# A change to a kernel

A Trainium2 kernel in Tile. Each change is traced through the code before it is run; then its result is given, and at the end why.

## The inputs

From the reference program:

~~~python
D_MODEL = 1024
BATCH = 1
SEQ = 1024
DEPTH = 2
CHUNK = 64
N_A = max(1, DEPTH // 2)
N_B = DEPTH - N_A
GDN_HEADS = 8
GDN_HEAD_DIM = 128
GDN_WIDTH = GDN_HEADS * GDN_HEAD_DIM
CONV_WIDTH = 4
SB_HEADS = 16
SB_HEAD_DIM = 64
SB_WIDTH = SB_HEADS * SB_HEAD_DIM
Q_BLOCK = 128
EPS = 1e-6
kernel_name = "yoco_gdn_stickbreaking_trunk"
_drawn_inputs = setup_inputs
def setup_inputs(seed: int = 0) -> dict:
    key = jax.random.key(seed)
    ks = jax.random.split(key, 24)
    D = D_MODEL
    nrm = lambda k, shape, s: jax.random.normal(k, shape, jnp.float32) * s
    dt = jnp.exp(jax.random.uniform(ks[8], (N_A, GDN_HEADS), minval=np.log(1e-3), maxval=np.log(1e-1)))
    return {
        "x": nrm(ks[0], (BATCH, SEQ, D), 1.0),
        "c": nrm(ks[1], (BATCH, D), 1.0),
        "norm_g": 1.0 + nrm(ks[2], (DEPTH, D), 0.02),
        "w_ada": nrm(ks[3], (DEPTH, D, 3 * D), 0.5 * D ** -0.5),
        "b_ada": nrm(ks[4], (DEPTH, 3 * D), 0.02),
        "w_in_a": nrm(ks[5], (N_A, D, 4 * GDN_WIDTH + 2 * GDN_HEADS), D ** -0.5),
        "conv_w_a": nrm(ks[6], (N_A, CONV_WIDTH, 3 * GDN_WIDTH), CONV_WIDTH ** -0.5),
        "a_log_a": jnp.log(jax.random.uniform(ks[7], (N_A, GDN_HEADS), minval=1.0, maxval=16.0)),
        "dt_bias_a": dt + jnp.log(-jnp.expm1(-dt)),
        "o_gain_a": 1.0 + nrm(ks[9], (N_A, GDN_HEAD_DIM), 0.02),
        "w_out_a": nrm(ks[10], (N_A, GDN_WIDTH, D), GDN_WIDTH ** -0.5),
        "kv_norm_g": 1.0 + nrm(ks[11], (D,), 0.02),
        "w_ada_kv": nrm(ks[12], (D, 2 * D), 0.5 * D ** -0.5),
        "b_ada_kv": nrm(ks[13], (2 * D,), 0.02),
        "w_kv": nrm(ks[14], (D, 2 * SB_WIDTH), D ** -0.5),
        "k_gain": 1.0 + nrm(ks[15], (SB_HEAD_DIM,), 0.02),
        "w_in_b": nrm(ks[16], (N_B, D, 2 * SB_WIDTH), D ** -0.5),
        "q_gain_b": 1.0 + nrm(ks[17], (N_B, SB_HEAD_DIM), 0.02),
        "w_out_b": nrm(ks[18], (N_B, SB_WIDTH, D), SB_WIDTH ** -0.5),
    }
def setup_inputs(seed=0):
    import zlib
    import numpy as np
    out = dict(_drawn_inputs(seed))
    spreads = {}
    factors = {'norm_g': 7.725,
     'b_ada': 2.929,
     'o_gain_a': 8.0,
     'kv_norm_g': 8.0,
     'b_ada_kv': 8.0,
     'k_gain': 8.0,
     'q_gain_b': 8.0}
    for name, (base, spread) in spreads.items():
        noise = np.random.default_rng([zlib.crc32(name.encode()), seed]).standard_normal(out[name].shape)
        drawn = base * np.exp(spread * noise) if base else spread * noise
        out[name] = __import__('jax').numpy.asarray(drawn.astype(out[name].dtype))
    for name, factor in factors.items():
        out[name] = (out[name] * factor).astype(out[name].dtype)
    return out
~~~

## The kernel

This version passes the check below. Parts that the changes do not touch are left out, as marked.

~~~python
from contextlib import ExitStack
import concourse.bass as bass
import concourse.tile as tile
from concourse import mybir
from concourse.masks import make_identity
from concourse._compat import with_exitstack
F32 = mybir.dt.float32
F32R = mybir.dt.float32r
I32 = mybir.dt.int32
AF = mybir.ActivationFunctionType
ALU = mybir.AluOpType
AX = mybir.AxisListType
PSUM = bass.MemoryType.PSUM
# ... lines 14 to 40 left out
):
    nc = tc.nc
    V, S, G, PE = nc.vector, nc.scalar, nc.gpsimd, nc.tensor
    dma = nc.sync.dma_start
    P = 128
    T = x.shape[1]
    D = x.shape[2]
    NT = T // P
    ND = D // P
    HA = 8
    NC = T // P
    NPB = 8
    HD = 64
    TH = T // 512
    xd = x[0]
    od = out[0]
    const = ctx.enter_context(tc.tile_pool(name="const", bufs=1, side="left"))
    wp = ctx.enter_context(tc.tile_pool(name="wp", bufs=2, side="left"))
    dr = ctx.enter_context(tc.tile_pool(name="dr", bufs=1, space=DRAM))
    pj_pool = ctx.enter_context(tc.tile_pool(name="pj", bufs=2, space=PSUM))
# ... lines 61 to 65 left out
    G.affine_select(out=tri, in_=ones, pattern=[[1, P]], base=0, channel_multiplier=-1,
                    compare_op=ALU.is_ge, fill=0.0)
    mske = const.tile([P, P], F32, name="mske")
    G.memset(mske, 0.0)
    G.affine_select(out=mske, in_=mske, pattern=[[1, P]], base=0, channel_multiplier=-1,
                    compare_op=ALU.is_ge, fill=NEG)
# ... lines 72 to 76 left out
        V.tensor_scalar(out=yi, in0=v.bitcast(I32), scalar1=1, scalar2=None, op0=ALU.arith_shift_right)
        V.tensor_scalar(out=yi, in0=yi, scalar1=-1, scalar2=0x5F3759DF, op0=ALU.mult, op1=ALU.add)
        for _ in range(3):
# ... lines 80 to 83 left out
    def mm3(ps, lh, ll, rh, rl, start, stop):
        PE.matmul(ps, lh, rh, start=start, stop=False)
        PE.matmul(ps, lh, rl, start=False, stop=False)
        PE.matmul(ps, ll, rh, start=False, stop=stop)
    NR = 8 * (2 + 6 + 1 + 2) + 1
    xs1 = dr.tile([NT, P, D], F32, name="x1_dram")
    xs2 = dr.tile([NT, P, D], F32, name="x2_dram")
    oTa = dr.tile([HA, P, T], F32, name="oTa_dram")
# ... lines 92 to 98 left out
    ccol = const.tile([P, 96], F32, name="ccol")
# ... lines 100 to 106 left out
    def mod_acc(pool, i, part, n0, wide, raw_bufs):
        src = mod_src[i][:, part * D + n0:part * D + n0 + wide].rearrange("(p k) n -> p k n", k=8)
        acc = pool.tile([P, wide], F32, name="macc", tag="macc", bufs=2 if raw_bufs < 4 else 3)
        for k in range(8):
            raw = pool.tile([P, wide], F32, name="mraw", tag="mraw", bufs=raw_bufs)
            dma(out=raw, in_=src[:, k])
            if k == 0:
                V.tensor_scalar(out=acc, in0=raw, scalar1=cact[:, 0:1], scalar2=None, op0=ALU.mult)
            else:
                V.scalar_tensor_tensor(out=acc, in0=raw, scalar=cact[:, k:k + 1], in1=acc,
                                       op0=ALU.mult, op1=ALU.add)
        return acc
# ... lines 119 to 122 left out
            raw = pool.tile([P, wide], F32, name="mraw", tag="mraw", bufs=raw_bufs)
# ... lines 124 to 126 left out
        S.copy(out=row, in_=pr[:1, :wide])
        return row
    def mod_fin(pool, ps_pool, ps_tag, i, part, accs, j0=0):
        t = pool.tile([P, ND], F32, name="mt", tag="mt", bufs=2)
        pc = ps_pool.tile([P, 512], F32, name="pc", tag=ps_tag)
        nj = accs[0].shape[1] // P
        np_ = accs[0].shape[0]
        js = slice(j0, j0 + nj * len(accs))
        for j in range(nj * len(accs)):
            PE.matmul(pc[:, j0 + j:j0 + j + 1], accs[j // nj][:, (j % nj) * P:(j % nj + 1) * P], ones[:np_, 0:1],
                      start=True, stop=True)
        V.tensor_tensor(out=t[:, js], in0=pc[:, js], in1=badac[i][:, part * 8 + js.start:part * 8 + js.stop],
                        op=ALU.add)
        if part == 0:
            V.tensor_copy(out=mod_sh[i][:, js], in_=t[:, js])
        elif part == 1:
            V.scalar_tensor_tensor(out=mod_gs[i][:, js], in0=t[:, js], scalar=1.0, in1=ngc[i][:, js],
                                   op0=ALU.add, op1=ALU.mult)
        else:
            pr = ps_pool.tile([P, 512], F32, name="pr", tag=ps_tag)
            PE.transpose(pr[:ND, :P], t, ident)
            row = pool.tile([ND, P], F32, name="grow", tag="grow", bufs=1)
            V.tensor_copy(out=row, in_=pr[:ND, :P])
            dma(out=gate_d[i].rearrange("(j p) -> j p", p=P), in_=row)
    def split_w(raw, shape, pool=None, eng=None, copy=None):
        hi = (pool or wp).tile(shape, F32R, name="whi", tag="whi")
        lo = (pool or wp).tile(shape, F32R, name="wlo", tag="wlo")
        (copy or S.copy)(out=hi, in_=raw)
        (eng or G).tensor_tensor(out=lo, in0=raw, in1=hi, op=ALU.subtract)
        return hi, lo
    def load_w(src):
        raw = wp.tile([P, src.shape[0] // P, src.shape[1]], F32, name="wraw", tag="wraw")
        dma(out=raw, in_=src.rearrange("(k p) n -> p k n", p=P))
        return raw
    def wout_raw(raw, w, k, gates):
        dma(out=raw, in_=w[k * P:(k + 1) * P, :])
        for hf in range(2):
            sl = slice(hf * 512, hf * 512 + 512)
            (V if k % 2 == 0 else G).tensor_tensor(out=raw[:, sl], in0=raw[:, sl], in1=gates[hf], op=ALU.mult)
    def wout_split(wo, raw, k):
        w = wo[k // 4][:, :, k % 4]
        S.copy(out=w[:, 0], in_=raw)
        V.tensor_tensor(out=w[:, 1], in0=raw, in1=w[:, 0], op=ALU.subtract)
    def wout_part(wo, w, k, gates):
        raw = wp.tile([P, D], F32, name="wraw", tag="wraw")
        wout_raw(raw, w, k, gates)
        wout_split(wo, raw, k)
    def load_gate(pool, i, tags):
        gates = []
        for hf in range(2):
            g = pool.tile([P, 512], F32, name="gate", tag=tags[hf])
            dma(out=g, in_=gate_d[i:i + 1, hf * 512:hf * 512 + 512].broadcast_to([P, 512]))
            gates.append(g)
        return gates
    def split_o(pool, oT, t, heads, tag, bufs, pool_hl, tags_hl):
        n = heads.stop - heads.start
        of = pool.tile([P, n, P], F32, name="of", tag=tag, bufs=bufs)
        dma(out=of, in_=oT[heads, :, t * P:(t + 1) * P].rearrange("h p t -> p h t"))
        oh = pool_hl.tile([P, n, P], F32R, name="oh", tag=tags_hl[0], bufs=2)
        ol = pool_hl.tile([P, n, P], F32R, name="ol", tag=tags_hl[1], bufs=2)
        S.copy(out=oh, in_=of)
        V.tensor_tensor(out=ol, in0=of, in1=oh, op=ALU.subtract)
        return oh, ol
    def out_proj(o, wo, heads, hf, resid, dst):
        sl = slice(hf * 512, (hf + 1) * 512)
        ps = pj_pool.tile([P, 512], F32, name="pj", tag="pj")
# ... lines 193 to 198 stand in the diff
    gA = [const.tile([P, HA, NC], F32, name=f"gA{i}") for i in range(4)]
    gcum, kdc, etot, beta = gA
    psA_stack = ctx.enter_context(ExitStack())
    wk_pool = psA_stack.enter_context(tc.tile_pool(name="wk", bufs=2, space=PSUM))
    dd_pool = psA_stack.enter_context(tc.tile_pool(name="dd", bufs=1, space=PSUM))
    ch_pool = psA_stack.enter_context(tc.tile_pool(name="ch", bufs=2, space=PSUM))
    o_pool = psA_stack.enter_context(tc.tile_pool(name="op", bufs=1, space=PSUM))
    with tc.tile_pool(name="st", bufs=2, side="right", reuse_waits="tile") as st:
        craw = st.tile([P, 8], F32, name="craw", bufs=1)
        dma(out=craw, in_=c[0].rearrange("(p k) -> p k", k=8))
        S.activation(out=cact, in_=craw, func=AF.Silu)
        vrow = st.tile([NR, P], F32, name="vrow", bufs=1)
        dma(out=vrow[0:16], in_=norm_g.rearrange("l (j p) -> (l j) p", p=P))
        dma(out=vrow[16:64], in_=b_ada.rearrange("l (j p) -> (l j) p", p=P))
        dma(out=vrow[64:72], in_=kv_norm_g.rearrange("(j p) -> j p", p=P))
        dma(out=vrow[72:88], in_=b_ada_kv.rearrange("(j p) -> j p", p=P))
        dma(out=vrow[88:89], in_=o_gain_a)
        crow = st.tile([96, P], F32, name="crow", bufs=1)
        dma(out=crow, in_=conv_w_a[0].rearrange("w (j p) -> (w j) p", p=P))
        pv = wk_pool.tile([P, 512], F32, name="pv", tag="wk")
        PE.transpose(pv[:, 0:NR], vrow, ident[:NR, :NR])
        PE.transpose(pv[:, 128:224], crow, ident[:96, :96])
        V.tensor_copy(out=vcol, in_=pv[:, 0:NR])
        V.tensor_copy(out=ccol, in_=pv[:, 128:224])
        ss = st.tile([P, NT], F32, name="ss", bufs=1)
        xss = [st.tile([P, D], F32, name="xt", tag="xt", bufs=8) for _ in range(NT)]
        def load_x(hf):
            for t in range(hf * 4, hf * 4 + 4):
                dma(out=xss[t], in_=xd[t * P:(t + 1) * P, :])
        def norm_x(hf):
            xs = xss[hf * 4:hf * 4 + 4]
            for i in range(4):
                junk = st.tile([P, D], F32, name="junk", tag="junk")
                S.activation(out=junk, in_=xs[i], func=AF.Square, accum_out=ss[:, hf * 4 + i:hf * 4 + i + 1])
            vv = st.tile([P, 4], F32, name="vv")
            V.tensor_scalar(out=vv, in0=ss[:, hf * 4:hf * 4 + 4], scalar1=1.0 / D, scalar2=EPS,
                            op0=ALU.mult, op1=ALU.add)
# ... lines 236 to 253 left out
        for hf in range(TH):
            norm_x(hf)
        for n0 in (0, 512):
# ... lines 257 to 269 left out
        G.affine_select(out=sel, in_=sel, pattern=[[0, 4], [-1, 4], [0, 8]], base=0, channel_multiplier=1,
                        compare_op=ALU.not_equal, fill=1.0)
        G.memset(diag, 0.0)
        G.affine_select(out=diag, in_=diag, pattern=[[4, 8], [-1, 32]], base=0, channel_multiplier=1,
                        compare_op=ALU.not_equal, fill=1.0)
# ... lines 275 to 277 left out
        V.tensor_copy(out=tinit.rearrange("p r i -> p (r i)"), in_=pi[:, :256])
    def project(hi, lo, src, hf):
        n = hi.shape[2]
        ps = pj_pool.tile([P, 512], F32, name="pj", tag="pj")
        for k in range(ND):
            mm3(ps[:n], hi[:, k], lo[:, k], src[hf][:, 0, k], src[hf][:, 1, k], k == 0, k == ND - 1)
        return ps
    with tc.tile_pool(name="gt", bufs=1, side="right", reuse_waits="tile") as gt:
        hi, lo = w_first[0]
        ba = gt.tile([16, T], F32, name="ba")
        for hf in range(TH):
            ps = project(hi, lo, hT, hf)
            S.copy(out=ba[:, hf * 512:hf * 512 + 512], in_=ps[:16])
        pb = wk_pool.tile([P, 512], F32, name="pb", tag="wk")
        for cc in range(NC):
# ... lines 293 to 295 left out
        dma(out=alb[:, 0, :], in_=a_log_a.broadcast_to([P, HA]))
        dma(out=alb[:, 1, :], in_=dt_bias_a.broadcast_to([P, HA]))
        S.activation(out=beta, in_=pbv[:, 0:8, :], func=AF.Sigmoid)
        y = gt.tile([P, HA, NC], F32, name="gy")
        V.tensor_tensor(out=y, in0=pbv[:, 8:16, :], in1=alb[:, 1, :][:, :, None].broadcast_to([P, HA, NC]),
                        op=ALU.add)
        u = gt.tile([P, HA, NC], F32, name="gu")
        V.scalar_tensor_tensor(out=u, in0=y, scalar=-1.0, in1=y, op0=ALU.mult, op1=ALU.min)
        S.activation(out=u, in_=u, func=AF.Exp)
        ea = gt.tile([P, HA], F32, name="ea")
        S.activation(out=ea, in_=alb[:, 0, :], func=AF.Exp)
        w1 = gt.tile([P, HA, NC], F32, name="gw1")
        S.activation(out=w1, in_=u, func=AF.Ln, bias=1.0)
        sr = gt.tile([P, HA, NC], F32, name="gsr")
        coef = [-1.0 / 6, 1.0 / 5, -1.0 / 4, 1.0 / 3, -1.0 / 2, 1.0]
        V.tensor_scalar(out=sr, in0=u, scalar1=coef[0], scalar2=coef[1], op0=ALU.mult, op1=ALU.add)
        for cf in coef[2:]:
            V.tensor_tensor(out=sr, in0=sr, in1=u, op=ALU.mult)
            V.tensor_scalar(out=sr, in0=sr, scalar1=cf, scalar2=None, op0=ALU.add)
        V.tensor_tensor(out=sr, in0=sr, in1=u, op=ALU.mult)
        mk = gt.tile([P, HA, NC], F32, name="gmk")
        V.tensor_scalar(out=mk, in0=u, scalar1=0.02, scalar2=None, op0=ALU.is_lt)
        V.tensor_tensor(out=sr, in0=sr, in1=w1, op=ALU.subtract)
        V.tensor_tensor(out=sr, in0=sr, in1=mk, op=ALU.mult)
        V.tensor_tensor(out=w1, in0=w1, in1=sr, op=ALU.add)
        V.scalar_tensor_tensor(out=w1, in0=y, scalar=0.0, in1=w1, op0=ALU.max, op1=ALU.add)
        V.scalar_tensor_tensor(out=w1, in0=w1, scalar=-1.0, in1=ea[:, :, None].broadcast_to([P, HA, NC]),
                               op0=ALU.mult, op1=ALU.mult)
        pg = wk_pool.tile([P, 512], F32, name="pgc", tag="wk")
        w1f = w1.rearrange("p h c -> p (h c)")
        PE.matmul(pg[:, 0:64], tri, w1f, start=True, stop=True)
        PE.matmul(pg[:, 64:128], ones, w1f, start=True, stop=True)
        f = lambda a: a.rearrange("p h c -> p (h c)")
        V.tensor_copy(out=f(gcum), in_=pg[:, 0:64])
        V.tensor_tensor(out=f(kdc), in0=pg[:, 64:128], in1=f(gcum), op=ALU.subtract)
        S.activation(out=f(etot), in_=pg[:, 64:128], func=AF.Exp)
        S.activation(out=f(kdc), in_=f(kdc), func=AF.Exp)
        pgt = wk_pool.tile([P, 512], F32, name="pgt", tag="wk")
        PE.transpose(pgt[:64, :P], f(gcum), ident)
        gT = gt.tile([64, P], F32, name="gT")
        V.tensor_copy(out=gT, in_=pgt[:64, :P])
# ... lines 337 to 358 stand in the diff
    for i in range(2):
# ... lines 360 to 373 stand in the diff
                pt = wk_pool.tile([P, 4, P], F32, name="ptk", tag="wk")
                for i in range(4):
                    cc = hf * 4 + i
                    PE.transpose(pt[:, i], qk[:, a, cc * P:(cc + 1) * P], ident)
                cs = slice(hf * 4, hf * 4 + 4)
                S.activation(out=sq, in_=pt, func=AF.Square)
                V.tensor_reduce(out=n2[:, a, cs], in_=sq, op=ALU.add, axis=AX.X)
# ... lines 381 to 406 stand in the diff
                for ii in range(2):
                    cc = hf * 4 + i + ii
                    sl = slice(cc * P, (cc + 1) * P)
                    PE.matmul(pg[:, ii], qk[:, 1, sl], qk[:, :, sl], start=True, stop=True)
                c2 = slice(hf * 4 + i, hf * 4 + i + 2)
# ... lines 412 to 424 stand in the diff
            dma(out=nd[b].rearrange("c r i -> r c i"), in_=nm[bs, :, bs])
        bf = gp.tile([P, 1024], F32, name="bf", tag="bf")
        for b in range(4):
            dma(out=bf[32 * b:32 * b + 32, :],
                in_=nd[b].rearrange("(a c) r i -> a c (r i)", a=1).broadcast_to([4, NC, 1024]))
        tt = gp.tile([P, 8, 32], F32, name="tt", tag="tt")
        G.tensor_copy(out=tt, in_=tinit)
        tmp = gp.tile([P, 8, 32], F32, name="ttmp", tag="ttmp")
        for j in range(31):
            nr, ni = j // 4 + 1, 31 - j
            V.tensor_tensor(out=tmp[:, :nr, :ni],
                            in0=bf[:, None, j * 32 + j + 1:j * 32 + 32].broadcast_to([P, nr, ni]),
                            in1=tt[:, :nr, j:j + 1].broadcast_to([P, nr, ni]), op=ALU.mult)
            V.tensor_tensor(out=tt[:, :nr, j + 1:], in0=tt[:, :nr, j + 1:], in1=tmp[:, :nr, :ni],
                            op=ALU.subtract)
        ud = dr.tile([4, 8, 4, NC, 32], F32, name="ud", tag="ud", bufs=2)
        U = Us[h % 2]
        for b in range(4):
# ... lines 443 to 472 stand in the diff
            for i in range(4):
                cc = hf * 4 + i
# ... lines 475 to 483 stand in the diff
            V.transpose(out=tb[bs, :, c0:c0 + 32], in_=U[bs, :, bs])
        blk = [slice(32 * b, 32 * b + 32) for b in range(4)]
        py = dd_pool.tile([P, NC, 32], F32, name="py", tag="dd")
        for a in (0, 2):
            for cc in range(NC):
                PE.matmul(py[blk[a + 1], cc], nm[blk[a], cc, blk[a + 1]], tb[blk[a], cc, 0:32],
                          start=True, stop=True)
# ... lines 491 to 496 stand in the diff
        for a in (0, 2):
            for cc in range(NC):
                PE.matmul(pu[blk[a], cc], y1[blk[a + 1], cc], U[blk[a + 1], cc, blk[a + 1]],
                          start=True, stop=True)
        V.tensor_scalar(out=tb[blk[1], :, 0:32], in0=pu[blk[1]], scalar1=-1.0, scalar2=None, op0=ALU.mult)
# ... lines 502 to 518 stand in the diff
        for hf in range(TH):
            po = o_pool.tile([P, 4, P], F32, name="po", tag="po")
            for i in range(4):
                cc = hf * 4 + i
                sl = slice(cc * P, (cc + 1) * P)
                if St is None:
                    yt = vn[:, cc]
                else:
                    pp = ch_pool.tile([P, P], F32, name="pp", tag="ch")
                    PE.matmul(pp, qk[:, 1, sl], St, start=True, stop=True)
# ... lines 529 to 538 stand in the diff
                    Sn = gp.tile([P, P], F32, name="Sn", tag="Sn", bufs=3)
                    if St is None:
                        V.tensor_copy(out=Sn, in_=pS)
                    else:
                        V.scalar_tensor_tensor(out=Sn, in0=St, scalar=etot[:, h, cc:cc + 1], in1=pS,
                                               op0=ALU.mult, op1=ALU.add)
# ... lines 545 to 553 stand in the diff
            so = gp.tile([P, 4], F32, name="so", tag="so")
            for i in range(4):
                sqo = gp.tile([P, P], F32, name="sqo", tag="sqo")
                S.activation(out=sqo, in_=osb[:, i], func=AF.Square, accum_out=so[:, i:i + 1])
            qe = gp.tile([P, 4], F32, name="qe", tag="qe")
            V.tensor_scalar(out=qe, in0=n2[:, 0, cs], scalar1=EPS, scalar2=EPS * P, op0=ALU.add, op1=ALU.mult)
# ... lines 560 to 612 stand in the diff
    ol = wp.tile([P, 2, 2, P], F32R, name="ol", tag="wlo")
    for t, tags in ((0, ("wraw", "wlo")), (1, ("whi", None))):
        xr = wp.tile([P, D], F32, name="xr", tag=tags[0])
        dma(out=xr, in_=xs1[t])
        dma(out=of[:, t], in_=oTa[rest, :, t * P:(t + 1) * P].rearrange("h p t -> p h t"))
        S.copy(out=oh[:, t], in_=of[:, t])
        V.tensor_tensor(out=ol[:, t], in0=of[:, t], in1=oh[:, t], op=ALU.subtract)
        x2 = wp.tile([P, D], F32, name="x2", tag=tags[1]) if tags[1] else None
        early[t] = xr, (oh[:, t], ol[:, t]), x2
# ... lines 622 to 624 left out
    hkT = xsp.tile([P, 2, ND, T], F32R, name="hkT")
    kp_ = kv_stack.enter_context(tc.tile_pool(name="kvp", bufs=2, side="right", reuse_waits="tile"))
    def x4(shape, dtype, name):
        return kp_.tile(shape, dtype, name=name, tag="x4", bufs=8)
    def rest_of_a(t):
        x2 = None
        if t in early:
            xr, o, x2 = early[t]
        else:
            o = split_o(kp_, oTa, t, rest, "of", 2, kp_, ("oh", "ol"))
            xr = x4([P, D], F32, "xr")
            dma(out=xr, in_=xs1[t])
# ... lines 637 to 643 stand in the diff
        V.tensor_scalar(out=sv, in0=sv, scalar1=1.0 / D, scalar2=EPS, op0=ALU.mult, op1=ALU.add)
        rs = rsqrt(kp_, sv, 1, "rsb")
        V.tensor_scalar(out=x2, in0=x2, scalar1=rs, scalar2=None, op0=ALU.mult)
        yield
        ts_ = slice(t * P, (t + 1) * P)
        for kk in range(0, ND, 4):
            pt = wk_pool.tile([P, 4, P], F32, name="ptx", tag="wk")
            for i in range(4):
                PE.transpose(pt[:, i], x2[:, (kk + i) * P:(kk + i + 1) * P], ident)
            xh = kp_.tile([P, 4, P], F32, name="xh", tag="x2k", bufs=5)
            S.copy(out=xh, in_=pt)
            dma(out=xhT[kk:kk + 4, :, ts_].rearrange("k p t -> p k t"), in_=xh)
            ht = kp_.tile([P, 4, P], F32, name="htk", tag="x2k", bufs=5)
            for i in range(4):
                V.tensor_scalar(out=ht[:, i], in0=xh[:, i], scalar1=mod_gs[2][:, kk + i:kk + i + 1],
                                scalar2=mod_sh[2][:, kk + i:kk + i + 1], op0=ALU.mult, op1=ALU.add)
            S.copy(out=hkT[:, 0, kk:kk + 4, ts_], in_=ht)
            G.tensor_tensor(out=hkT[:, 1, kk:kk + 4, ts_], in0=ht, in1=hkT[:, 0, kk:kk + 4, ts_],
                            op=ALU.subtract)
    lo_, up_ = slice(0, 64), slice(64, 128)
    gain = kp_.tile([P, 3, HD], F32, name="gain", bufs=1)
    dma(out=gain[:, 0], in_=q_gain_b.broadcast_to([P, HD]))
    dma(out=gain[:, 1], in_=k_gain.rearrange("(a d) -> a d", a=1).broadcast_to([P, HD]))
    V.tensor_tensor(out=gain[:, 2], in0=gain[:, 0], in1=gain[:, 1], op=ALU.mult)
    hT = [bigp.tile([P, 2, ND, 512], F32R, name="hbT", tag=f"big{hf}") for hf in range(TH)]
    def kv_weights(n):
        c0 = n * 256
        parts = []
        for k0 in (0, 4):
            raw = load_w(w_kv[k0 * P:(k0 + 4) * P, c0:c0 + 256])
            if k0 == 0:
                parts.append(split_w(raw, [P, 4, 256], None, V))
            else:
                hi, lo = x4([P, 4, 256], F32R, "kwh"), x4([P, 4, 256], F32R, "kwl")
                S.copy(out=hi, in_=raw)
                V.tensor_tensor(out=lo, in0=raw, in1=hi, op=ALU.subtract)
                parts.append((hi, lo))
        return parts
    def kv_half(n, parts, hf):
        c0 = n * 256
        kv = x4([P, 4, 256], F32, "kv")
        n2 = kp_.tile([P, 4, 4], F32, name="n2b", tag="n2b") if n < 4 else None
        for t in range(4):
            ps = pj_pool.tile([P, 512], F32, name="pj", tag="pj")
            sl = slice((hf * 4 + t) * P, (hf * 4 + t + 1) * P)
            for k in range(ND):
                hi, lo = parts[k // 4]
# ... lines 691 to 693 left out
            if n < 4:
                sq = kp_.tile([P, 256], F32, name="sqb", tag="sqb", bufs=1)
# ... lines 696 to 701 left out
        n2 = n2.rearrange("p t g -> p (t g)")
        V.tensor_scalar(out=n2, in0=n2, scalar1=1.0 / HD, scalar2=EPS, op0=ALU.mult, op1=ALU.add)
        rn = rsqrt(kp_, n2, 16, "rnb")
        kg = kv.rearrange("p t (g d) -> p (t g) d", d=HD)
        V.tensor_tensor(out=kg, in0=kg, in1=rn[:, :, None].broadcast_to([P, 16, HD]), op=ALU.mult)
        V.tensor_tensor(out=kg, in0=kg, in1=gain[:, 2:3, :].broadcast_to([P, 16, HD]), op=ALU.mult)
# ... lines 708 to 716 left out
        dma(out=xh, in_=xhT[n])
        S.activation(out=xh, in_=xh, func=AF.Identity, scale=mod_gs[1][:, n:n + 1], bias=mod_sh[1][:, n:n + 1])
        for hf in range(TH):
# ... lines 720 to 739 left out
    with tc.manual_schedule(engines={PE.engine}):
# ... lines 741 to 743 left out
        for _ in kv:
# ... lines 745 to 750 left out
    bp = ctx.enter_context(tc.tile_pool(name="bp", bufs=1, side="right", reuse_waits="tile"))
# ... lines 752 to 759 left out
    G.affine_select(out=mskf, in_=mskf, pattern=[[-1, P]], base=0, channel_multiplier=1,
                    compare_op=ALU.is_gt, fill=NEG)
    V.tensor_copy(out=maskr[:, 0], in_=ident)
    V.tensor_copy(out=maskr[:, 1], in_=mskf)
# ... lines 764 to 769 left out
    Kh, vt, Qs, rq, nrq, sz, oT, bts = {}, {}, {}, {}, {}, {}, {}, {}
    def load_k(p, e):
        hr = halves[e]
        Kh[p, e] = kh = bp.tile([P, T], F32R, name="Kh", tag="Kh", bufs=2)
        for hf in range(TH):
            ts_ = slice(hf * 512, hf * 512 + 512)
# ... lines 776 to 783 left out
        dma(out=vf, in_=vd[:, :, p * P + e * HD:p * P + (e + 1) * HD])
        V.tensor_copy(out=v2[:, :, 0], in_=vf)
        G.tensor_tensor(out=v2[:, :, 1], in0=vf, in1=v2[:, :, 0], op=ALU.subtract)
    def project_steps(hi, lo, hf):
        ps = pj_pool.tile([P, 512], F32, name="pj", tag="pj")
        for k in range(ND):
            mm3(ps, hi[:, k], lo[:, k], hT[hf][:, 0, k], hT[hf][:, 1, k], k == 0, k == ND - 1)
            if k == 5 and sqs:
                norms(*next(iter(sqs)))
            if k < ND - 1:
                yield
        return ps
    n2, sqs = {}, {}
    def norms(p, hf):
        pn = pj_pool.tile([P, 4, 2], F32, name="pn", tag="pj")
        sq = sqs.pop((p, hf))
        for t in range(4):
            PE.matmul(pn[:, t], sq[:, t * P:(t + 1) * P], bones, start=True, stop=True)
        V.tensor_scalar(out=n2[p][:, hf * 8:hf * 8 + 8], in0=pn.rearrange("p t e -> p (t e)"), scalar1=1.0 / HD,
                        scalar2=EPS, op0=ALU.mult, op1=ALU.add)
# ... lines 804 to 811 left out
    def stage_q(p):
        q0, q1 = Qs[p, 0], Qs[p, 1] = [bp.tile([P, T], F32R, name="Qs", tag="Qs", bufs=4) for _ in range(2)]
        hi, lo = split_w(load_w(w_in_b[0][:, p * P:(p + 1) * P]), [P, ND, P], None, G, V.tensor_copy)
        n2[p] = bp.tile([P, 16], F32, name="n2q", tag="n2q", bufs=2)
        for hf in range(TH):
            ps = yield from project_steps(hi, lo, hf)
            ts_ = slice(hf * 512, hf * 512 + 512)
            sqs[p, hf] = sq = bp.tile([P, 512], F32, name="sqq", tag="sqq", bufs=1)
            S.activation(out=sq, in_=ps, func=AF.Square)
            S.copy(out=q0[lo_, ts_], in_=ps[lo_])
            S.copy(out=q1[up_, ts_], in_=ps[up_])
            V.tensor_tensor(out=q0[up_, ts_], in0=ps[lo_], in1=q0[lo_, ts_], op=ALU.subtract)
            V.tensor_tensor(out=q1[lo_, ts_], in0=ps[up_], in1=q1[up_, ts_], op=ALU.subtract)
            yield
    def stage_z(p):
        hi, lo = split_w(load_w(w_in_b[0][:, D + p * P:D + (p + 1) * P]), [P, ND, P], None, G, V.tensor_copy)
        for hf in (1, 0):
            ps = yield from project_steps(hi, lo, hf)
            sz[p, hf] = s = bp.tile([P, 512], F32, name="szb", tag="szb", bufs=3)
# ... lines 831 to 853 left out
        V.tensor_tensor_scan(out=kr, data0=kr, data1=kr, initial=1.0, op0=ALU.mult, op1=ALU.bypass)
        G.tensor_tensor(out=bt[:, :n - 1], in0=bt[:, :n - 1], in1=kp[:, 1:n], op=ALU.mult)
        yield
    def turn(p, e, g, j0):
# ... lines 858 to 860 left out
        last = j0 == 2 * g
# ... lines 862 to 865 left out
        S.copy(out=wh[:, :nb], in_=pt[:, :nb])
        V.tensor_tensor(out=wl[:, :nb], in0=pt[:, :nb], in1=wh[:, :nb], op=ALU.subtract)
        return wh, wl
    def gather(u, p, e, g, j0, w):
        wh, wl = w
        nj = 2 * g + 2
        last = j0 + 2 == nj
        for jj in range(2):
            j = j0 + jj
            ql = 1 if last and jj == 1 else 0
            sl = slice(2 * jj, 2 * jj + 2 - ql)
            dst = pa[:, u % 2, ql * P:256]
# ... lines 878 to 880 left out
        if last:
# ... lines 882 to 884 left out
            hr, xr = halves[e], halves[1 - e]
# ... lines 886 to 891 left out
    def projections():
        for p in range(NPB):
            if p > 0:
                yield from stage_z(p - 1)
            yield from stage_q(p)
        yield from stage_z(NPB - 1)
    def out_steps(wo, t):
        of = bp.tile([P, ND, P], F32, name="of", tag="Qs", bufs=4)
        dma(out=of[:, :NPB - 1], in_=oTb[:, :, t * P:(t + 1) * P].rearrange("h p t -> p h t"))
        xr = bp.tile([P, D], F32, name="xr2", tag="bt", bufs=BTB)
        dma(out=xr, in_=xs2[t])
        oh = wp.tile([P, ND, P], F32R, name="oh", tag="whi")
        ol = wp.tile([P, ND, P], F32R, name="ol", tag="wlo")
        o = oT[NPB - 1, t // 2][:, t % 2 * P:t % 2 * P + P]
        for d, r in ((slice(0, NPB - 1), of[:, :NPB - 1]), (NPB - 1, o)):
            S.copy(out=oh[:, d], in_=r)
            V.tensor_tensor(out=ol[:, d], in0=r, in1=oh[:, d], op=ALU.subtract)
        for hf in range(2):
            sl = slice(hf * 512, (hf + 1) * 512)
            ps = pj_pool.tile([P, 512], F32, name="pj", tag="pj")
            for k in range(ND):
                w = wo[k // 4][:, :, k % 4, sl]
                mm3(ps, oh[:, k], ol[:, k], w[:, 0], w[:, 1], k == 0, k == ND - 1)
                if k < ND - 1:
                    yield
            V.tensor_tensor(out=xr[:, sl], in0=ps, in1=xr[:, sl], op=ALU.add)
            dma(out=od[t * P:(t + 1) * P, sl], in_=xr[:, sl])
            yield
    def out_all():
        wo = [bigp.tile([P, 2, 4, D], F32R, name="wo", tag=f"big{1 - i}") for i in range(2)]
        gates = load_gate(bp, 1, ("sqq", "ktl"))
        for k in range(ND):
            wout_part(wo, w_out_b[0], k, gates)
            yield
# ... lines 926 to 934 stand in the diff
    for p, e, g in units:
        starts.append(pos)
        for j0 in range(0, 2 * g + 2, 2):
            last = j0 == 2 * g
            turns.append((pos, (p, e, g, j0)))
            pos += 384 if last else 512
        ends.append(pos)
    half, total = pos // NPB // 2, pos
    def do_turn(k):
        turned[k] = turn(*k)
    for i, (x, k) in enumerate(turns):
        at(x, do_turn, k)
        u = units.index(k[:3])
        y = turns[i + LAG][0] + 1 if i + LAG < len(turns) else total + 600 * (i + LAG - len(turns))
        at(y + (FD if k[3] == 0 else 0), lambda u, k: gather(u, *k, turned.pop(k)), u, k)
    prev = -1e9
    for i, (p, e, t) in enumerate(tiles):
# ... lines 952 to 955 left out
        for b in range(t // 4 + 1):
            prev = max(prev + 1, lead + 150 * b)
            at(prev, next, w)
    proj, fin = projections(), out_all()
    step = 2 * half / 32
    for i in range(22):
        at(-1e6 + i, next, proj)
    n = 32 * NPB - 22
    for i in range(n):
        at((i + 22 - 16) * step - AHEAD - SLACK, next, proj, None)
    for p in range(NPB):
        x = 2 * half * p
        at(x - half - AHEAD + 900 if p else -2e6, load_k, p, 0)
        at(x - half + 1500 if p else -2e6 + 1, load_v, p, 0)
        at(x - AHEAD + 900 if p else -2e6 + 2, load_k, p, 1)
# ... lines 971 to 975 left out
    with tc.manual_schedule(engines={nc.tensor.engine}):
        for _, _, fn, args in sorted(steps, key=lambda s: s[:2]):
# ... lines 978 to 981 left out
def kernel(**inputs):
# ... lines 983 to 988 left out
    arrays, args = {}, []
    for name in _INS:
        a = _np.ascontiguousarray(inputs[name])
        arrays[f"in_{name}_dram"] = a
        args.append(nc.dram_tensor(f"in_{name}_dram", a.shape, _mybir.dt.from_np(a.dtype), kind="ExternalInput").ap())
    for i, (shape, dtype) in enumerate(_OUTS):
        dt = _mybir.dt.from_np(_np.dtype(dtype))
        args.append(nc.dram_tensor(f"out_{i}_dram", shape, dt, kind="ExternalOutput").ap())
# ... lines 997 to 1001 left out
~~~

## The check

Each version is built for the chip and then run in the instruction-level simulator with its race detector on. The run must end, and the outputs must be finite and agree with the reference within bounds. A version can fail by a data race, a semaphore race, a deadlock, NaN or inf, wrong values, a read of memory that it has not written, or a refusal by the build. The simulator fills memory that was never written with NaN and refuses most reads of bytes that still belong to an earlier tile. Tile gives a tile its slot at its first write; tiles of one tag take their slots in the order in which the code first writes them, while other ready work may be reordered; a deadlock over slots is found when the kernel is built.

## Change 1, to the kernel above

~~~diff
--- before.py
+++ after.py
@@ -193,6 +193,8 @@
         for i, k in enumerate(range(heads.start, heads.stop)):
             w = wo[k // 4][:, :, k % 4, sl]
             mm3(ps, o[0][:, i], o[1][:, i], w[:, 0], w[:, 1], i == 0, k == heads.stop - 1)
+            if k < heads.stop - 1:
+                yield
         V.tensor_tensor(out=dst, in0=ps, in1=resid, op=ALU.add)
     bigp = ctx.enter_context(tc.tile_pool(name="bigp", bufs=1, side="left"))
     hT = [bigp.tile([P, 2, ND, 512], F32R, name="hT", tag=f"big{hf}") for hf in range(TH)]
@@ -337,22 +339,31 @@
         dma(out=gTd, in_=gT)
     gdn_stack = ctx.enter_context(ExitStack())
     gp = gdn_stack.enter_context(tc.tile_pool(name="gp", bufs=1, side="right", reuse_waits="tile"))
+    def project_steps(hi, lo, hf):
+        ps = pj_pool.tile([P, 512], F32, name="pj", tag="pj")
+        for k in range(ND):
+            mm3(ps, hi[:, k], lo[:, k], hT[hf][:, 0, k], hT[hf][:, 1, k], k == 0, k == ND - 1)
+            if k < ND - 1:
+                yield
+        return ps
     def conv_silu(h, part, dst, beside=None):
         j = part * 8 + h
         hi, lo = w_first[1] if j == 0 else split_w(load_w(w_in_a[0][:, j * P:(j + 1) * P]), [P, ND, P])
         xp = gp.tile([P, 3 + T], F32, name="xp", tag="xp", bufs=2)
         G.memset(xp[:, 0:3], 0.0)
         for hf in range(TH):
-            ps = project(hi, lo, hT, hf)
+            ps = yield from project_steps(hi, lo, hf)
             sl = slice(hf * 512, hf * 512 + 512)
             S.copy(out=xp[:, 3 + hf * 512:515 + hf * 512], in_=ps)
             S.activation(out=dst[:, sl], in_=ps, func=AF.Copy, scale=ccol[:, 72 + j:73 + j])
+            if hf == TH - 1:
+                for w in range(3):
+                    V.scalar_tensor_tensor(out=dst, in0=xp[:, w:w + T], scalar=ccol[:, 24 * w + j:24 * w + j + 1],
+                                           in1=dst, op0=ALU.mult, op1=ALU.add)
+                S.activation(out=dst, in_=dst, func=AF.Silu)
+            yield
             if beside:
-                beside(hf)
-        for w in range(3):
-            V.scalar_tensor_tensor(out=dst, in0=xp[:, w:w + T], scalar=ccol[:, 24 * w + j:24 * w + j + 1],
-                                   in1=dst, op0=ALU.mult, op1=ALU.add)
-        S.activation(out=dst, in_=dst, func=AF.Silu)
+                yield from beside(hf)
     tb = gp.tile([P, NC, 64], F32, name="tb")
     G.memset(tb, 0.0)
     Us = []
@@ -360,14 +371,39 @@
         U = gp.tile([P, NC, P], F32, name=f"U{i}")
         G.memset(U, 0.0)
         Us.append(U)
-    BESIDE = ()
     mods = [(0, 2), (2, 1), (2, 0), (1, 1), (1, 0), (1, 2)]
-    def stage_qk(h):
-        qk = gp.tile([P, 2, T], F32, name="qk", tag="qk", bufs=3)
-        conv_silu(h, 0, qk[:, 0])
-        conv_silu(h, 1, qk[:, 1])
-        n2 = gp.tile([P, 2, NC], F32, name="n2", tag="n2", bufs=2)
-        kdec = gp.tile([P, NC, P], F32, name="kdec", tag="kdec", bufs=2)
+    sts = [{} for _ in range(HA)]
+    def stage_q(h):
+        sts[h]["qk"] = gp.tile([P, 2, T], F32, name="qk", tag="qk", bufs=3)
+        yield from conv_silu(h, 0, sts[h]["qk"][:, 0])
+    def stage_k(h):
+        yield from conv_silu(h, 1, sts[h]["qk"][:, 1])
+    def stage_vz(h, together):
+        st = sts[h]
+        st["vT"] = vT = gp.tile([P, T], F32, name="vT", tag="vT")
+        st["szs"] = szs = []
+        wz = []
+        def silu_z(hf):
+            if not wz:
+                wz.extend(split_w(load_w(w_in_a[0][:, (24 + h) * P:(25 + h) * P]), [P, ND, P]))
+            ps = yield from project_steps(*wz, hf)
+            if h < HA - 1:
+                sz = gp.tile([P, 512], F32, name="sz", tag="sz", bufs=3)
+            else:
+                sz = gp.tile([P, 512], F32, name="szl", tag="mraw", bufs=2)
+            S.activation(out=sz, in_=ps, func=AF.Silu)
+            szs.append(sz)
+            yield
+        if together:
+            yield from conv_silu(h, 2, vT, silu_z)
+        else:
+            yield from conv_silu(h, 2, vT)
+            st["z"] = silu_z
+    def stage_n(h):
+        st = sts[h]
+        qk = st["qk"]
+        st["n2"] = n2 = gp.tile([P, 2, NC], F32, name="n2", tag="n2", bufs=2)
+        st["kdec"] = kdec = gp.tile([P, NC, P], F32, name="kdec", tag="kdec", bufs=2)
         for a in range(2):
             for hf in range(TH):
                 sq = gp.tile([P, 4, P], F32, name="sq", tag="sq")
@@ -381,26 +417,29 @@
                 if a == 1:
                     V.tensor_tensor(out=kdec[:, cs], in0=pt,
                                     in1=kdc[:, h, cs][:, :, None].broadcast_to([P, 4, P]), op=ALU.mult)
+                if (a, hf) != (1, 1):
+                    yield
         nf = gp.tile([P, NC], F32, name="nf", tag="nf", bufs=2)
         V.tensor_scalar(out=nf, in0=n2[:, 1], scalar1=EPS, scalar2=None, op0=ALU.add)
         rk = rsqrt(gp, nf, NC, "rk")
-        nk = gp.tile([P, NC], F32, name="nk", tag="nk", bufs=2)
+        st["nk"] = nk = gp.tile([P, NC], F32, name="nk", tag="nk", bufs=2)
         V.tensor_tensor(out=nk, in0=nf, in1=rk, op=ALU.mult)
-        b2 = gp.tile([P, NC], F32, name="b2", tag="b2", bufs=2)
+        st["b2"] = b2 = gp.tile([P, NC], F32, name="b2", tag="b2", bufs=2)
         V.tensor_tensor(out=b2, in0=rk, in1=rk, op=ALU.mult)
         V.tensor_tensor(out=b2, in0=b2, in1=beta[:, h], op=ALU.mult)
-        attn = gp.tile([P, NC, P], F32, name="attn", tag="attn", bufs=2)
-        nm = gp.tile([P, NC, P], F32, name="nm", tag="nm", bufs=2)
+    def stage_g(h):
+        st = sts[h]
+        qk, b2 = st["qk"], st["b2"]
+        st["attn"] = attn = gp.tile([P, NC, P], F32, name="attn", tag="attn", bufs=2)
+        st["nm"] = nm = gp.tile([P, NC, P], F32, name="nm", tag="nm", bufs=2)
         for hf in range(TH):
-            cs = slice(hf * 4, hf * 4 + 4)
             gb = gp.tile([P, 4, P], F32, name="gb", tag="gb")
             dma(out=gb, in_=gTd[h * NC + hf * 4:h * NC + hf * 4 + 4, :].rearrange("c t -> (c t)")
                 .partition_broadcast(P).rearrange("p (c t) -> p c t", t=P))
             e1 = gp.tile([P, 4, P], F32, name="e1", tag="e1")
-            e2 = gp.tile([P, 4, P], F32, name="e2", tag="e2")
             for i in range(4):
-                V.scalar_tensor_tensor(out=e1[:, i], in0=gb[:, i], scalar=gcum[:, h, hf * 4 + i:hf * 4 + i + 1], in1=mske,
-                                       op0=ALU.subtract, op1=ALU.add)
+                V.scalar_tensor_tensor(out=e1[:, i], in0=gb[:, i], scalar=gcum[:, h, hf * 4 + i:hf * 4 + i + 1],
+                                       in1=mske, op0=ALU.subtract, op1=ALU.add)
             S.activation(out=e1, in_=e1, func=AF.Exp)
             for i in range(0, 4, 2):
                 pg = wk_pool.tile([P, 2, 2, P], F32, name="pgr", tag="wk")
@@ -412,13 +451,16 @@
                 V.tensor_tensor(out=attn[:, c2], in0=pg[:, :, 0], in1=e1[:, i:i + 2], op=ALU.mult)
                 for ii in range(2):
                     cc = hf * 4 + i + ii
-                    V.scalar_tensor_tensor(out=nm[:, cc], in0=pg[:, ii, 1], scalar=b2[:, cc:cc + 1], in1=e1[:, i + ii],
-                                           op0=ALU.mult, op1=ALU.mult)
-            S.activation(out=gb, in_=gb, func=AF.Exp)
-            gbf = gb.rearrange("p c t -> p (c t)")
-            ts_ = slice(hf * 512, hf * 512 + 512)
-            V.tensor_tensor(out=qk[:, 1, ts_], in0=qk[:, 1, ts_], in1=gbf, op=ALU.mult)
-            G.tensor_tensor(out=qk[:, 0, ts_], in0=qk[:, 0, ts_], in1=gbf, op=ALU.mult)
+                    V.scalar_tensor_tensor(out=nm[:, cc], in0=pg[:, ii, 1], scalar=b2[:, cc:cc + 1],
+                                           in1=e1[:, i + ii], op0=ALU.mult, op1=ALU.mult)
+                if i == 2:
+                    S.activation(out=gb, in_=gb, func=AF.Exp)
+                    gbf = gb.rearrange("p c t -> p (c t)")
+                    ts_ = slice(hf * 512, hf * 512 + 512)
+                    V.tensor_tensor(out=qk[:, 1, ts_], in0=qk[:, 1, ts_], in1=gbf, op=ALU.mult)
+                    G.tensor_tensor(out=qk[:, 0, ts_], in0=qk[:, 0, ts_], in1=gbf, op=ALU.mult)
+                if (hf, i) != (1, 2):
+                    yield
         nd = dr.tile([4, NC, 32, 32], F32, name="nd", tag="nd", bufs=2)
         for b in range(4):
             bs = slice(32 * b, 32 * b + 32)
@@ -443,30 +485,11 @@
             bs = slice(32 * b, 32 * b + 32)
             dma(out=ud[b].rearrange("r m c i -> (m c) r i"), in_=tt[bs])
             dma(out=U[bs, :, bs], in_=ud[b].rearrange("r m c i -> (r m) c i"))
-        return dict(qk=qk, kdec=kdec, n2=n2, nk=nk, b2=b2, attn=attn, nm=nm, U=U)
-    def stage_v(h, st):
-        st["vT"] = vT = gp.tile([P, T], F32, name="vT", tag="vT")
-        st["szs"] = szs = []
-        wz = []
-        def silu_z(hf):
-            if not wz:
-                wz.extend(split_w(load_w(w_in_a[0][:, (24 + h) * P:(25 + h) * P]), [P, ND, P]))
-            ps = project(*wz, hT, hf)
-            if h < HA - 1:
-                sz = gp.tile([P, 512], F32, name="sz", tag="sz", bufs=3)
-            else:
-                sz = gp.tile([P, 512], F32, name="szl", tag="mraw", bufs=2)
-            S.activation(out=sz, in_=ps, func=AF.Silu)
-            szs.append(sz)
-        if h in BESIDE:
-            conv_silu(h, 2, vT, silu_z)
-        else:
-            conv_silu(h, 2, vT)
-            silu_z(0)
-            silu_z(1)
-    def stage_vt(h, st):
+        st["U"] = U
+    def stage_vt(h):
+        st = sts[h]
         nk, vT = st["nk"], st["vT"]
-        vn = gp.tile([P, NC, P], F32, name="vn", tag="vn")
+        st["vn"] = vn = gp.tile([P, NC, P], F32, name="vn", tag="vn")
         for hf in range(TH):
             cs = slice(hf * 4, hf * 4 + 4)
             pt = wk_pool.tile([P, 4, P], F32, name="ptv", tag="wk")
@@ -475,9 +498,10 @@
                 PE.transpose(pt[:, i], vT[:, cc * P:(cc + 1) * P], ident)
             V.tensor_tensor(out=vn[:, cs], in0=pt, in1=nk[:, cs][:, :, None].broadcast_to([P, 4, P]),
                             op=ALU.mult)
-        st["vn"] = vn
-    def stage_d(h, st):
-        U, nm = st["U"], st["nm"]
+            if hf == 0:
+                yield
+    def stage_d(h):
+        U, nm = sts[h]["U"], sts[h]["nm"]
         for b in range(3):
             bs = slice(32 * b, 32 * b + 32)
             c0 = 32 * (b % 2)
@@ -491,6 +515,7 @@
         y1 = gp.tile([P, NC, 32], F32, name="y1", tag="y1")
         for a in (0, 2):
             S.copy(out=y1[blk[a + 1]], in_=py[blk[a + 1]])
+        yield
         pu = dd_pool.tile([P, NC, 32], F32, name="pu", tag="dd")
         for cc in range(NC):
             PE.matmul(pu[blk[1], cc], U[blk[1], cc, blk[1]], y1[blk[1], cc], start=True, stop=True)
@@ -502,17 +527,20 @@
         for a in (0, 2):
             V.tensor_scalar(out=U[blk[a], :, blk[a + 1]], in0=pu[blk[a]], scalar1=-1.0, scalar2=None,
                             op0=ALU.mult)
+        yield
         lo_, up_ = slice(0, 64), slice(64, 128)
         py = dd_pool.tile([P, NC, 64], F32, name="py2", tag="dd")
         for cc in range(NC):
             PE.matmul(py[up_, cc], nm[lo_, cc, up_], tb[lo_, cc], start=True, stop=True)
         y2 = gp.tile([P, NC, 64], F32, name="y2", tag="y2")
         S.copy(out=y2[up_], in_=py[up_])
+        yield
         pu = dd_pool.tile([P, NC, 64], F32, name="pu2", tag="dd")
         for cc in range(NC):
             PE.matmul(pu[lo_, cc], y2[up_, cc], U[up_, cc, up_], start=True, stop=True)
         V.tensor_scalar(out=U[lo_, :, up_], in0=pu[lo_], scalar1=-1.0, scalar2=None, op0=ALU.mult)
-    def stage_c(h, st):
+    def stage_c(h):
+        st = sts[h]
         qk, kdec, b2, attn, U, vn, n2, szs = (st[i] for i in ("qk", "kdec", "b2", "attn", "U", "vn", "n2", "szs"))
         St = None
         osbs = []
@@ -529,10 +557,12 @@
                     yt = gp.tile([P, P], F32, name="yt", tag="yt", bufs=2)
                     V.tensor_tensor(out=yt, in0=vn[:, cc], in1=pp, op=ALU.subtract)
                     PE.matmul(po[:, i], qk[:, 0, sl], St, start=True, stop=False)
+                    yield
                 pw = ch_pool.tile([P, P], F32, name="pw", tag="ch")
                 PE.matmul(pw, U[:, cc], yt, start=True, stop=True)
                 vv = gp.tile([P, P], F32, name="vv", tag="vv", bufs=2)
                 V.tensor_scalar(out=vv, in0=pw, scalar1=b2[:, cc:cc + 1], scalar2=None, op0=ALU.mult)
+                yield
                 if cc < NC - 1:
                     pS = ch_pool.tile([P, P], F32, name="pS", tag="ch")
                     PE.matmul(pS, kdec[:, cc], vv, start=True, stop=True)
@@ -545,9 +575,12 @@
                 PE.matmul(po[:, i], attn[:, cc], vv, start=St is None, stop=True)
                 if cc < NC - 1:
                     St = Sn
+                if i < 3:
+                    yield
             osb = gp.tile([P, 4, P], F32, name="osb", tag="osb", bufs=2)
             S.copy(out=osb, in_=po)
             osbs.append(osb)
+            yield
         for hf in range(TH):
             cs = slice(hf * 4, hf * 4 + 4)
             osb = osbs[hf]
@@ -560,53 +593,90 @@
             V.scalar_tensor_tensor(out=so, in0=so, scalar=1.0 / P, in1=qe, op0=ALU.mult, op1=ALU.add)
             ro = rsqrt(gp, so, 4, "ro")
             V.tensor_tensor(out=osb, in0=osb, in1=ro[:, :, None].broadcast_to([P, 4, P]), op=ALU.mult)
+            yield
             pt = ch_pool.tile([P, 4, P], F32, name="pto", tag="ch")
             for i in range(4):
                 PE.transpose(pt[:, i], osb[:, i], ident)
             V.scalar_tensor_tensor(out=szs[hf], in0=pt.rearrange("p a b -> p (a b)"), scalar=ogain,
                                    in1=szs[hf], op0=ALU.mult, op1=ALU.mult)
             dma(out=oTa[h, :, hf * 512:hf * 512 + 512], in_=szs[hf])
-    pend = None
-    sts = {0: stage_qk(0)}
+    first, rest = slice(0, HA - 2), slice(HA - 2, HA)
+    wo = []
+    def first_heads():
+        for t in range(NT):
+            o = split_o(gp, oTa, t, first, "xp", 2, wp, ("whi", "wlo"))
+            for hf, tag in ((0, "e1"), (1, "y2")):
+                sl = slice(hf * 512, hf * 512 + 512)
+                xr = gp.tile([P, 512], F32, name="xra", tag=tag)
+                dma(out=xr, in_=xd[t * P:(t + 1) * P, sl])
+                xp_ = gp.tile([P, 512], F32, name="xpa", tag="macc", bufs=2)
+                yield from out_proj(o, wo, first, hf, xr, xp_)
+                dma(out=xs1[t, :, sl], in_=xp_)
+                yield
+    def load_out():
+        gates = load_gate(gp, 0, ("sq", "gb"))
+        wpair = gp.tile([P, 2, D], F32, name="wpair", tag="qk", bufs=3)
+        raws = [wp.tile([P, D], F32, name="wraw", tag="wraw") for _ in range(2)] + [wpair[:, 0], wpair[:, 1]]
+        for k in range(4):
+            wout_raw(raws[k], w_out_a[0], k, gates)
+        wo.extend(bigp.tile([P, 2, 4, D], F32R, name="wo", tag=f"big{i}") for i in range(2))
+        for k in range(4):
+            wout_split(wo, raws[k], k)
+        for k in range(4, ND):
+            wout_part(wo, w_out_a[0], k, gates)
+    def stream():
+        yield from stage_q(0)
+        yield from stage_k(0)
+        for h in range(HA):
+            last = h == HA - 1
+            yield from stage_vz(h, last)
+            if not last:
+                yield from stage_q(h + 1)
+                yield from stage_k(h + 1)
+                for hf in range(TH):
+                    yield from sts[h]["z"](hf)
+    steps = []
+    def at(pos, fn, *args):
+        steps.append((pos, len(steps), fn, args))
+    def run(pos, gap, gen, n):
+        for i in range(n):
+            at(pos + gap * i, next, gen, None)
+    LQ, LG, D0, DS, VT, C0, CS, LO = 9.3, 2, 30.3, 2, 25.3, 38.3, 2, 4
+    proj = stream()
+    N = 32 + 64 * HA - 32
+    for i in range(N):
+        at(i, next, proj, None)
+    cend = -1
     for h in range(HA):
-        if h + 1 < HA:
-            sts[h + 1] = stage_qk(h + 1)
-        if pend is not None:
-            mod_fin(gp, wk_pool, "wk", *pend)
-            pend = None
-        if h < HA - 1:
-            stage_v(h, sts[h])
-        stage_vt(h, sts[h])
-        if h == HA - 2:
-            stage_v(HA - 1, sts[HA - 1])
-        if h == HA - 1:
-            gates = load_gate(gp, 0, ("sq", "gb"))
-            wpair = gp.tile([P, 2, D], F32, name="wpair", tag="qk", bufs=3)
-            raws = [wp.tile([P, D], F32, name="wraw", tag="wraw") for _ in range(2)] + [wpair[:, 0], wpair[:, 1]]
-            for k in range(4):
-                wout_raw(raws[k], w_out_a[0], k, gates)
-            wo = [bigp.tile([P, 2, 4, D], F32R, name="wo", tag=f"big{i}") for i in range(2)]
-            for k in range(4):
-                wout_split(wo, raws[k], k)
-            for k in range(4, 6):
-                wout_part(wo, w_out_a[0], k, gates)
-        stage_d(h, sts[h])
-        stage_c(h, sts.pop(h))
+        b = 32 + 64 * h
+        q0 = b - 48 if h else 0
+        n, g = stage_n(h), stage_g(h)
+        run(q0 + 16 + LQ, 1, n, 2)
+        run(q0 + 32 + LQ, 1, n, 2)
+        run(q0 + 32 + LQ + 2, LG, g, 4)
+        late = 16 if h == 0 else 0
+        run(max(b + VT, cend + 2), 1, stage_vt(h), 2)
+        run(b + D0 + late, DS, stage_d(h), 4)
+        c0 = max(b + C0 + late, cend)
+        c = stage_c(h)
+        run(c0, CS, c, 23)
+        cend = c0 + 23 * CS
+        run(cend + 0.1, 0, c, 1)
+        run(cend + LO, 2, c, 2)
         if h < len(mods):
             i, part = mods[h]
-            pend = (i, part, [mod_acc(gp, i, part, n0, 512, 2) for n0 in (0, 512)])
-    for k in range(6, ND):
-        wout_part(wo, w_out_a[0], k, gates)
-    first, rest = slice(0, HA - 2), slice(HA - 2, HA)
-    for t in range(NT):
-        o = split_o(gp, oTa, t, first, "xp", 2, wp, ("whi", "wlo"))
-        for hf, tag in ((0, "e1"), (1, "e2")):
-            sl = slice(hf * 512, hf * 512 + 512)
-            xr = gp.tile([P, 512], F32, name="xra", tag=tag)
-            dma(out=xr, in_=xd[t * P:(t + 1) * P, sl])
-            xp_ = gp.tile([P, 512], F32, name="xpa", tag="macc", bufs=2)
-            out_proj(o, wo, first, hf, xr, xp_)
-            dma(out=xs1[t, :, sl], in_=xp_)
+            def mod_a(i=i, part=part):
+                accs = [mod_acc(gp, i, part, n0, 512, 2) for n0 in (0, 512)]
+                yield
+                mod_fin(gp, wk_pool, "wk", i, part, accs)
+            m = mod_a()
+            run(b + 10, 60, m, 2)
+    at(N - 0.5, load_out)
+    fh = first_heads()
+    run(N, 1, fh, NT * 2 * (first.stop - first.start))
+    with tc.manual_schedule(engines={PE.engine}):
+        for _, _, fn, args in sorted(steps, key=lambda s: s[:2]):
+            fn(*args)
     early = {}
     of = wp.tile([P, 2, 2, P], F32, name="of", tag="wraw")
     oh = wp.tile([P, 2, 2, P], F32R, name="oh", tag="whi")
@@ -637,7 +707,8 @@
         x2 = x2 or x4([P, D], F32, "x2")
         for hf in range(2):
             sl = slice(hf * 512, hf * 512 + 512)
-            out_proj(o, wo, rest, hf, xr[:, sl], x2[:, sl])
+            for _ in out_proj(o, wo, rest, hf, xr[:, sl], x2[:, sl]):
+                pass
         G.dma_start(out=xs2[t], in_=x2)
         sv = kp_.tile([P, 1], F32, name="sv", tag="sv")
         S.activation(out=xr, in_=x2, func=AF.Square, accum_out=sv)
@@ -926,9 +997,7 @@
         for g in GS:
             for t in (2 * g, 2 * g + 1):
                 yield from out_steps(wo, t)
-    steps = []
-    def at(pos, fn, *args):
-        steps.append((pos, len(steps), fn, args))
+    steps.clear()
     turned = {}
     starts, ends, turns = [], [], []
     pos = 0
~~~

### Trace

1. Hunks in order.
- `out_proj` becomes a generator, yielding when `k < heads.stop - 1`.
- `project_steps` is added, and `conv_silu` yields and finishes the convolution inside `hf == 1`.
- `BESIDE` goes; `stage_qk` splits into `stage_q`, `stage_k`, `stage_n`, `stage_g`; `stage_v` becomes `stage_vz`.
- Tag `e2` goes.
- `stage_vt`, `stage_d` and `stage_c` gain yields.
- The head loop becomes `steps`, sorted by position, under `manual_schedule` on PE.
- `load_out` and `first_heads` are new; `xra` takes tag `y2`.
- `rest_of_a` drains the generator, and `steps.clear()` reuses `at`.

2. Do the yield counts match the scheduled calls? `project_steps` yields 7 times, plus one per half: 16 for q, 16 for k. `stage_vz` gives 16, or 32 when together; the two z halves give 16. The total is 32 + 7·64 + 32 = 512, and `N` = 32+512-32 = 512. `stage_n` has 3 yields and 4 calls. `stage_g` has 3 and 4, `stage_vt` 1 and 2, `stage_d` 3 and 4. Nothing is cut off.

3. `stage_c`: the first half yields 2+3+3+2+1 = 11 and the second 3+3+3+2+1 = 12, giving 23, exactly `run(c0, CS, c, 23)`. Then come 2 more yields and the end: 3 calls. `first_heads` yields 5+1 per half, so 8·2·6 = 96 = `NT * 2 * 6`. The last `dma(out=xs1...)` precedes the last yield.

4. Is every value made before its reader? With b = 32+64h, v(h) runs at b..b+15, q(h+1) at b+16..31, k(h+1) at b+32..47 and z(h) at b+48..63. With q0 = b-48, q ends at q0+15 and `stage_n` starts at q0+25.3. k ends at q0+31 and its transposes start at q0+41.3. `b2` is ready at q0+42.3, and `stage_g` runs from q0+43.3 to q0+49.3, after `stage_n` has read the unscaled `qk`. For h=0, U is written at 49.3 and `stage_d` starts at 78.3.

5. Can `stage_c(1)` look up `vn` before `stage_vt(1)` sets it? cend(0) = 86.3+46 = 132.3, so vt(1) is at 134.3 and 135.3, while c0(1) = max(96+38.3, 132.3) = 134.3. This is a near tie in floating point. In units of 2^-47, 38.3 is an integer m. The direct sum 96+38.3 rounds to multiples of 4. The other path rounds to multiples of 2 at 70.3, then to multiples of 4 at 132.3. An odd m is a tie that goes to the even multiple, the same multiple of 4 as the direct rounding. For m = 2 mod 4 both paths tie with equal parity, since they differ by an exact 2. The positions are equal, and the sort falls to `len(steps)`, where vt was registered first. vn[:,0:4] is written before `vn[:, 0]` is read, and vn[:,4:8] is written at 135.3, before cc=4.

6. Last head: the order is v half 0 at 480..487, z at 488..495, v half 1 at 496..503, z at 504..511. vt(7) is at max(505.3, 502.3), after the full `vT`. d(7) is at 510.3..516.3 and c(7) at 518.3, by which time `szs` has two entries (495, 511).

7. Slot lifetimes; a new tile wanted while the old one still has later readers could deadlock.
- `qk` has 3 buffers: qk(3) at 176, c(0) done by 132.3.
- `vn` has 1: vn(1) at 134.3, c(0)'s last read before 132.3.
- `n2` has 2: n2(2) first written at 137.3, c(0)'s second norm read at 136.3. Close, but ordered.
- `kdec`, `b2`, `attn`: written for h=2 at 153.3, 154.3, 155.3, after 132.3.
- `osb`: c(1) makes its first near 154, c(0) ends at 138.3.
- `sz` has 3: sz(1) from 151, c(0) ends at 138.3.
- `vT`: vT(2) from 167, vt(1) at 135.3.
- U[0] is rewritten at 161.3, after 132.3.

8. Does `xra` in `y2` collide with `stage_d(7)`? `y2` is written at 514.3 and read at 516.3. `first_heads` reaches its second half at 512+6 = 518. Both tiles are 512 floats. `e1` was last used at 481.3. `macc` serves mod_fin until 352+70 = 422. `mraw` ends there too, before `szl` at 495. Closed by position.

9. `load_out` at 511.5: the last read of old `hT` is at 511, so `big0`/`big1` can be released. `wpair` takes the slot of qk(5), done at 436.3; qk(7) keeps its own. `sq` and `gb` are idle after 481.3. `wo` is filled before `first_heads` at 512. The two `wraw` raws are split before `wout_part` asks for more. oTa heads 0 to 5 are stored by about 442.3.

10. PSUM: pj 2, wk 2, dd 1, ch 2, op 1 make 8 banks. Groups held open across yields are the `pj` group and `po[:, i]`. The Trainium skill says a `first_mm` clears bits over its own 2 KiB bank in the written quadrants. While `po[:, i]` is open, the intervening matmuls go to `ch`, `wk`, `dd` and `pj` banks; c(h+1) never starts before cend(h). Only one `pj` generator is active at a time, since `first_heads` starts after 511. No group loses its bits.

11. PE order follows the sorted calls. Could PE wait on something traced later? Each `wk`, `dd` and `ch` tile is evacuated within its own call, and `y1`, `y2` are written one call before their reader. No such wait appears.

12. Names: `c = stage_c(h)` rebinds the input `c`, whose printed use, `craw`, lies earlier. `hT`, `stage_q` and `project_steps` are rebound only after the first schedule has run. `mod_a` binds `i` and `part` by default. In `rest_of_a` the drained loop runs all matmuls and the final add. `next(gen, None)` matches `at`'s argument form. Space shrinks by `e2`.

13. The forecast is a pass. The riskiest access is `vn` in `stage_c(1)` at the tied position 134.3, closed by the registration order of `run(max(b + VT, cend + 2), 1, stage_vt(h), 2)`. Next is the `n2` reuse, 136.3 against 137.3. What remains is the builder's behaviour on the long PE schedule.

Verdict before the run: it passes the check (chance of passing: 88 in 100).

### Result

The version passed the check.

## Why change 1 passed

A near version produced NaN or inf:

~~~text
NonfiniteError: oTa_dram_83 has 98304 nan elements, 100%
~~~

From that version to this one:

~~~diff
--- before.py
+++ after.py
@@ -662,4 +662,5 @@
         run(c0, CS, c, 23)
         cend = c0 + 23 * CS
+        run(cend + 0.1, 0, c, 1)
         run(cend + LO, 2, c, 2)
         if h < len(mods):
~~~

The pass depends on each generator being resumed once more than its number of yields wherever code follows its last yield, because a generator's code after the last `next(gen, None)` never runs and no error reports it. `stream` (512 yields, 512 calls) and `first_heads` (96 and 96) have no work after their last yield and need no extra call. `stage_c` yields 11 + 12 = 23 times in its first loop and twice in its tail, so it needs 26 calls. `run(c0, CS, c, 23)`, `run(cend + 0.1, 0, c, 1)` and `run(cend + LO, 2, c, 2)` supply 26.

Call 24 normalises half 0. Call 25 transposes and stores it, then normalises half 1. Only call 26 reaches the second `dma(out=oTa[h, :, hf * 512:hf * 512 + 512], in_=szs[hf])`.

The near version lacks the middle `run`, which leaves 25 calls. Columns 512 to 1023 of `oTa` are then never stored, for any head. `split_o` over `first` reads 6 heads × 128 × 128 = 98304 elements, the number in the message. It is 100% NaN because a time tile from t = 4 on lies wholly in the missing half. The message names only `oTa_dram_83`, so the read through `split_o` is inferred from that size.

The deciding rule, that a generator's code after its last resume is never emitted, comes from the code; the NaN fill of unwritten memory is the check's.

On a chip. No chip run of this version is shown, and a pass in the simulator leaves that open.

The trace in hindsight. The forecast was right. Step 3 decided it: 23 calls plus "3 calls" for the tail of `stage_c`, the very count the near version breaks. Step 2 did the same for `stream`, `stage_n`, `stage_g`, `stage_vt` and `stage_d`, and step 3 for `first_heads`. Step 13 ranked the `vn` tie as riskiest and did not name the tail count.

Step 8 is false in "`mraw` ends there too", meaning 422: `mod_acc` of the last modulation runs at 362, and the `mod_fin` at 422 uses no `mraw`. The conclusion stands, since `szl` comes at 495.

The pass settles step 13's doubt about the build of the long PE schedule. It also agrees with the order found for `vn` at 134.3 and for `n2`, 136.3 before 137.3.

To carry over. When a stage becomes a generator driven by a fixed number of `next(gen, None)` calls, count its yields over all loop trips and require one call more wherever work, such as a final store, follows the last yield.
